# A change to a kernel

A Trainium2 kernel in raw Bass. Each change is traced through the code before it is run; then its result is given, and at the end why.

## The inputs

From the reference program:

~~~python
D_MODEL = 1024
BATCH = 1
SEQ = 512
DEPTH = 1
CHUNK = 64
SSD_HEADS = 16
SSD_HEAD_DIM = 64
SSD_INNER = SSD_HEADS * SSD_HEAD_DIM
SSD_GROUPS = 2
SSD_STATE = 128
SSD_CONV = 4
SSD_SCAN_CHUNK = CHUNK
CONV_DIM = SSD_INNER + 2 * SSD_GROUPS * SSD_STATE
SB_HEADS = 16
SB_HEAD_DIM = 64
SB_INNER = SB_HEADS * SB_HEAD_DIM
SB_BLOCK = 128
N_BRANCH = 2
IN_SIZES = (SSD_INNER, CONV_DIM, SSD_HEADS, SB_INNER, SB_INNER, SB_INNER, SB_INNER, N_BRANCH * D_MODEL)
IN_COLS = sum(IN_SIZES)
EPS = 1e-6
NSA_HEADS = 8
NSA_KV_GROUPS = 2
NSA_HEAD_DIM = 64
CMP_LEN = 32
CMP_STRIDE = 16
CMP_HIDDEN = 128
SLC_LEN = 64
N_SELECT = 16
WINDOW = 512
Q_BLOCK = 128
FORCE_SCORE = 1e4
HGRN_HEADS = 4
HGRN_KEY_DIM = 128
HGRN_VAL_DIM = 128
HGRN_CHUNK = 64
D_FF = -(-8 * D_MODEL // (3 * 256)) * 256
RMS_EPS = 1e-6
NSA_WIDTH = NSA_HEADS * NSA_HEAD_DIM
NSA_KV_WIDTH = NSA_KV_GROUPS * NSA_HEAD_DIM
HGRN_KEY_WIDTH = HGRN_HEADS * HGRN_KEY_DIM
HGRN_VAL_WIDTH = HGRN_HEADS * HGRN_VAL_DIM
def setup_inputs(seed=0):
    out = dict(first_inputs(seed))
    for name, value in second_inputs(seed + 1).items():
        if name != "x":
            out[name + "_2"] = value
    return out
def setup_inputs(seed=0):
    import zlib
    import numpy as np
    out = dict(_drawn_inputs(seed))
    spreads = {}
    factors = {'b_gate': 8.0,
     'd_skip': 2.67,
     'norm_mix_2': 6.008,
     'q_norm_2': 8.0,
     'k_norm_2': 8.0,
     'cmp_pos_k_2': 3.506,
     'hgrn_lb_logits_2': 3.363,
     'hgrn_o_norm_2': 8.0,
     'norm_ffn_2': 16.727,
     'cmp_pos_v_2': 6.54}
    for name, (base, spread) in spreads.items():
        noise = np.random.default_rng([zlib.crc32(name.encode()), seed]).standard_normal(out[name].shape)
        drawn = base * np.exp(spread * noise) if base else spread * noise
        out[name] = jnp.asarray(drawn.astype(out[name].dtype))
    for name, factor in factors.items():
        out[name] = (out[name] * factor).astype(out[name].dtype)
    return out
~~~

## The kernel

This version passes the check below. Parts that the changes do not touch are left out, as marked.

~~~python
from contextlib import ExitStack
import numpy as np
import concourse.bass as bass
from concourse import mybir
ALU = mybir.AluOpType
ACT = mybir.ActivationFunctionType
AX = mybir.AxisListType
F32 = mybir.dt.float32
F32R = mybir.dt.float32r
BF16 = mybir.dt.bfloat16
U8 = mybir.dt.uint8
P = 128
T = 512
D = 1024
NT = T // P
# ... lines 16 to 18 left out
HD = 64
# ... lines 20 to 24 left out
SH = 16
# ... lines 26 to 43 left out
def weave(*streams, weights=None):
    ends = [np.arange(1, len(s) + 1) for s in streams]
    if weights:
        ends[0] = np.cumsum(weights)
    keyed = [((ends[n][i] - 0.5) / ends[n][-1], n, i, x) for n, s in enumerate(streams) for i, x in enumerate(s)]
    return [x for *_, x in sorted(keyed, key=lambda k: k[:3])]
def plan():
    blocks, tiles, steps = [], [], []
    def tile(kind, i):
        tiles.append((kind, i))
        return len(tiles) - 1
# ... lines 55 to 61 left out
    def token(w, col, kind, half, src, k0=0, kn=NK):
# ... lines 63 to 89 left out
    for row in normed(["x"], gap=1):
        steps += row[::-1] if row[-1][0] != "turn" else row
    steps.append(("small", "dt", tile("dt_t", 0)))
    for j in range(XC // 2):
        block_ = feature("w_in", [(XBC0 + 256 * j, 256)], [("xbc", 2 * j), ("xbc", 2 * j + 1)], "AA")
        if j == 1:
            block_ = weave(block_, [("dt", i) for i in range(3)])
        steps += block_
        if j == 0:
            steps.append(("smallturn", "dt", tile("dt", 0)))
        if j == 2:
            steps.append(("ssd_decay",))
        if j >= 1:
            steps.extend([("xturn", 2 * j - 2), ("xturn", 2 * j - 1)])
    kq = []
    for name, c0 in (("k", K0), ("q", Q0)):
        for j in range(4):
            kq += feature("w_in", [(c0 + 256 * j, 256)], [(name, 2 * j), (name, 2 * j + 1)], "AA")
    steps += weave([("ssd", c, part) for c in range(NT) for part in range(5)], kq)
    for half in range(2):
# ... lines 110 to 116 stand in the diff
    steps += weave([("sb", u) for u in range(SH * NT)], gs)
    steps += [("sb", SH * NT + i) for i in range(SB_LAG + 1)]
    for j in range(4):
        steps += feature("w_in", [(ZS0 + 256 * j, 256)], [("z_sb", 2 * j), ("z_sb", 2 * j + 1)], "AA")
    for c in range(NK):
        steps += feature("gate_sb", [(G0 + D + P * c, P), (P * c, P)], [("gate2", c), ("y_sb", c)], "AB")
    for c in range(NK):
        steps.append(("merge", c))
# ... lines 125 to 127 left out
    steps += out1[:-8] + last_block(out1[-8:], rows_[:7])
    steps += kv[:2] + [("positions",)] + rows_[7] + kv[2:4] + rows_[8] + kv[4:5] + rows_[9] + kv[5:6] + rows_[10] + kv[6:]
    steps += feature("w_in_2", [(KC0, 256)], [("kcv", 0), ("kcv", 1)], "AA")
    steps.append(("pos",))
    qn = token("w_in_2", 0, "qn", 0, "A")
    steps += qn[:8] + last_block(qn[8:], normed(["qk"], ()))
    steps.append(("small", "gates", tile("gates_t", 0)))
    head = lambda h: feature("w_in_2", [(HQ0 + P * h, P), (HF0 + P * h, P)], [("hq", h), ("hf", h)], "AA")
    steps += weave([("compress", i) for i in range(4)] + [("qkturn", i, tile("turn_qk", i)) for i in range(6)], head(0))
    steps.append(("smallturn", "gates", tile("gates", 0)))
    steps += weave([("cmp", qt, i) for qt in range(NT) for i in range(3)], token("w_in_2", HI0, "hi", 0, "A"))
# ... lines 139 to 152 left out
        for half in range(2):
# ... lines 154 to 181 left out
    begun, done, ended, end = [], [], [], {}
# ... lines 183 to 203 left out
        end[g] = (who, count[who])
    bank, before = {}, {}
# ... lines 206 to 211 left out
        before[g] = last.get(bank[g])
# ... lines 213 to 250 left out
def plan_splits():
# ... lines 252 to 257 left out
    for s in STEPS:
# ... lines 259 to 266 left out
        if s[0] == "gemm":
            b = BLOCKS[s[1]]
            for j, k in sliced(b, s[2]):
                ts = [j] if b["form"] == "token" else range(NT)
                need[s[1], j, k] = max(last[b["srcs"][j], t, b["kb"] + k] for t in ts)
# ... lines 272 to 278 left out
class Columns:
    def __init__(self, spans):
        self.spans, self.width = {}, 0
        for name, n in spans:
            self.spans[name] = slice(self.width, self.width + n)
            self.width += n
    def at(self, name):
        return self.spans[name]
# ... lines 287 to 297 stand in the diff
LAST_DOWN = len(TILES) - 8
MERGE_AFTER = max(n for n, b in enumerate(BLOCKS) if b["w"] == "gate_sb")
TURNS = [s for s in SPLITS if s[0] in ("turn", "nsa")]
def block_of(kind):
# ... lines 302 to 305 left out
T_READY = [sum(s[0] == "tile" for s in PRODUCTS[:p + 1]) for p in range(len(PRODUCTS))]
def emit(nc, dram, spill, out):
    ctx = ExitStack()
    with ctx:
        def sb(name, shape, dt=F32):
            return ctx.enter_context(nc.sbuf_tensor(name, shape, dt))
        def sem(name):
            return ctx.enter_context(nc.semaphore(name))
        wraw = [sb(f"wraw{i}", [P, PIECE]) for i in range(2)]
        whi = [sb(f"whi{i}", [P, BLK], F32R) for i in range(2)]
        wlo = [sb(f"wlo{i}", [P, BLK], F32R) for i in range(2)]
        swraw = sb("swraw", [P, NK * 24])
        sw2 = sb("sw2", [P, NK * 48], F32R)
        halves_of_small = lambda cols: sw2[:, 0:2 * NK * cols].rearrange("p (a b c) -> p a b c", b=2, c=cols)
        small_by_chunk = lambda cols: swraw[:, 0:NK * cols].rearrange("p (a c) -> p a c", c=cols)
        a_hi, a_lo = sb("a_hi", [P, NK, T], F32R), sb("a_lo", [P, NK, T], F32R)
        b_hi, b_lo = sb("b_hi", [P, NK, T], F32R), sb("b_lo", [P, NK, T], F32R)
        ACTS = {"A": (a_hi, a_lo), "B": (b_hi, b_lo)}
        cst = sb("cst", [P, CST.width])
# ... lines 325 to 338 stand in the diff
            if len(shape) == 3:
                v = v.rearrange("p (a b c) -> p a b c", b=shape[1], c=shape[2])
            return v
        used = [0]
# ... lines 343 to 347 left out
        ident = cst[:, CST.at("ident")]
# ... lines 349 to 354 left out
        identb = cstb[:, CSTB.at("ident")]
        strict = cstb[:, CSTB.at("strict")]
        after = cstb[:, CSTB.at("after")]
        def V(name, i=0, n=1):
            a = VEC.at(name).start
            return vec[:, a + i:a + i + n]
# ... lines 361 to 366 left out
        xdd = mem(56, [D])
        sc = mem(60, [2, P])
        ee = mem(61, [2, 4, P])
# ... lines 370 to 375 stand in the diff
        craw = mem(0, [2, T])
        cacc = mem(48, [2, T])
        csig = mem(52, [2, T])
# ... lines 379 to 396 left out
        qt_ = mem(8, [NT, 512])
        kcf = mem(48, [2, T])
        kc2 = mem(24, [2, 2, T])
# ... lines 400 to 405 stand in the diff
        cpT = mem(10, [NT, 2, P])
        vcd = mem(14, [2, 4, HD])
        hid = mem(52, [2, 2, 32])
# ... lines 409 to 413 left out
        np_ = [mem(kb, [2, T]) for kb in (24, 28, 60)]
# ... lines 415 to 418 left out
        hset = [[mem(kb, [T]) for kb in kbs] for kbs in ((72, 74, 76, 78), (4, 6, 8, 78))]
        hqk = [[mem(kb, [T]) for kb in kbs] for kbs in ((80, 86), (84, 82))]
# ... lines 421 to 447 left out
        s_w = [sem(f"s_w{i}") for i in range(2)]
        s_sw = sem("s_small_weights")
        s_cst, s_ident = sem("s_constants"), sem("s_identity")
        s_tri, s_hg = sem("s_decays_spread"), sem("s_hgrn_gated")
        s_x = [sem(f"s_x{t}") for t in range(NT)]
        s_row = {name: sem("s_row_" + name) for name in ROWS}
        s_yz, s_spill, s_back = sem("s_gated"), sem("s_residual_stored"), sem("s_residual_back")
        s_kc2, s_pos, s_posr = sem("s_kc_spread"), sem("s_positions_hidden"), sem("s_positions_read")
        s_hi, s_lo = sem("s_weights_hi"), sem("s_weights_lo")
        s_shi, s_slo = sem("s_small_hi"), sem("s_small_lo")
        s_blk, s_tile = sem("s_block_used"), sem("s_tile_summed")
        s_end = {"V": sem("s_tile_read_v"), "S": sem("s_tile_read_s")}
        s_split = sem("s_chunk_split")
        s_round = sem("s_chunk_rounded")
        s_sg = sem("s_sigmoid")
        s_conv, s_csig, s_cx = sem("s_conv"), sem("s_conv_sigmoid"), sem("s_conv_silu")
        s_aux = sem("s_aux_summed")
        s_auxend = {"V": sem("s_aux_read_v"), "S": sem("s_aux_read_s")}
        s_ss, s_rec, s_rt, s_norm = sem("s_squares"), sem("s_mean"), sem("s_root"), sem("s_normed")
        s_dt, s_dte, s_ex = sem("s_dt"), sem("s_dt_exp"), sem("s_decays")
        s_xd = sem("s_x_dt")
# ... lines 469 to 475 stand in the diff
        s_out = sem("s_stored")
        s_hid4, s_hidz = sem("s_hidden_repeated"), sem("s_hidden_zero")
        s_late, s_hc = sem("s_late_constants"), sem("s_hgrn_constants")
        s_hid, s_gelu, s_kc, s_kct, s_kcr, s_vcd = (sem("s_hidden"), sem("s_gelu"), sem("s_kc"), sem("s_kc_turned"),
                                                    sem("s_kc_read"), sem("s_vc_ready"))
        s_cqk, s_cs, s_ce, s_cp, s_ctr, s_cpt = (
            sem("s_cmp_logits"), sem("s_cmp_shifted"), sem("s_cmp_exp"), sem("s_cmp_weights"), sem("s_cmp_turned"),
            sem("s_cmp_wT"))
        s_nqk, s_nmx, s_np, s_nw, s_ntr, s_npt, s_npv, s_nm = (
            sem("s_nsa_logits"), sem("s_nsa_max"), sem("s_nsa_exp"), sem("s_nsa_weights"), sem("s_nsa_turned"),
            sem("s_nsa_wT"), sem("s_nsa_summed"), sem("s_nsa_out"))
        s_nf, s_pads = sem("s_nsa_factors"), sem("s_nsa_pads_zero")
        s_hlb, s_hlev = sem("s_lower"), sem("s_hgrn_operands")
# ... lines 489 to 494 left out
        def width(n):
            return BLOCKS[n]["kn"] * sum(c for _, c in BLOCKS[n]["spans"])
        def piece(n, i):
            return slice(PIECE * i, min(PIECE * i + PIECE, width(n)))
# ... lines 499 to 511 left out
        def end_sem(kind):
            who, n = end_of(kind)
            return s_end[who], n
# ... lines 515 to 523 left out
        def _(sp):
            by_token = lambda ap: ap.rearrange("(a p) d -> p a d", p=P)
            for t in range(NT):
                if t == 2:
                    sp.dma_start(cst[:, :], dram["cst"]).then_inc(s_ident, 16)
                    sp.dma_start(rows["x"], dram["norm_pre"]).then_inc(s_row["x"], 16)
                sp.dma_start(xt[:, t, :], by_token(dram["x"])[:, t, :]).then_inc(s_x[t], 16)
            sp.dma_start(swraw[:, 0:NK * SH], dram["w_dt"]).then_inc(s_sw, 16)
            for n in range(NB):
# ... lines 533 to 544 left out
                if n == LATE:
                    sp.wait_ge(s_pv, SH * NT)
# ... lines 547 to 570 left out
            for half in range(2):
                for t in range(NT):
                    sp.wait_ge(*ended(LAST_DOWN + 4 * half + t))
# ... lines 574 to 577 left out
        def _(pe):
            def mm(o, lhsT, rhs, start, stop, **kw):
                return nc.tensor.matmul(o, lhsT, rhs, start=start, stop=stop, **kw)
# ... lines 581 to 623 left out
            def turn(name, t, half, g):
                src = {"x": xt, "y": xs, "mix": xn, "hgrn": mixt, "ffn": xn}[name]
                if (name, t, half) == ("x", 0, 0):
                    pe.wait_ge(s_ident, 16)
# ... lines 628 to 643 left out
            def small_turn(kind, g, cols):
                pe.wait_ge(*end_sem(kind + "_t"))
# ... lines 646 to 665 left out
            def compress(i):
# ... lines 667 to 687 left out
                if i == 3:
                    pe.wait_ge(s_norm, norm_no("kc", 0))
                    nc.tensor.transpose(bank[4][:, 0:32], kcn[0:32, :], ident[0:32, 0:32]).then_inc(s_kct, 1)
# ... lines 691 to 712 left out
            def nsa(u):
# ... lines 714 to 751 left out
                if u < UNITS:
# ... lines 753 to 761 left out
                    if kend <= 256:
                        ps = bank[BANK_LOGITS + u % 2][:, 0:2 * kend].rearrange("p (a b) -> p a b", b=kend)
                        mm(ps, qT[:, r, P * qt:P * qt + P], kpad[g][:, :, 0:kend], True, False)
                        mm(ps[:, :, kend - P:kend], identb, after.unsqueeze(1).to_broadcast([P, 2, P]), False, True)                            .then_inc(s_nqk, 2)
                    else:
                        for b in range(2):
                            ps = nsa_logits(u, b)
                            mm(ps, qT[:, r, P * qt:P * qt + P], kpad[g][:, b, 0:kend], True, False)
                            mm(ps[:, kend - P:kend], identb, after, False, True).then_inc(s_nqk, 1)
# ... lines 771 to 822 left out
            def ssd_decay():
# ... lines 824 to 826 left out
                mm(ps[:, 64:128], ones, adt, True, True).then_inc(s_aux, 1)
            def ssd(c, part):
# ... lines 829 to 846 left out
                if part < 4:
                    pe.wait_ge(s_cst, 32)
                    ps = free_aux(("decay", c, part))
                    mm(ps[:, :], identb, after.unsqueeze(1).to_broadcast([P, 4, P]), True, False)
                    n = 4 * c + part
                    pe.wait_ge(s_tri, n + 1)
                    mm(ps[:, :], ones_r, b_hi[:, n % 4, :], False, False)
                    mm(ps[:, :], ones_r, b_lo[:, n % 4, :], False, True).then_inc(s_aux, 1)
                    if part >= 1:
                        y_diag(part - 1)
                if part == 4:
                    if c > 0:
                        pe.wait_ge(s_st, 2 * c)
                        for g in range(2):
                            ps = free_aux(("y_off", c, g))
                            mm(ps[:, :], bct[:, 2 + g, ts], state[:, g, :], True, True).then_inc(s_aux, 1)
                    y_diag(3)
                    if c < NT - 1:
                        pe.wait_ge(s_xd, 2 * c + 2)
                        for g in range(2):
                            ps = free_aux(("state", c, g))
                            mm(ps[:, :], btok[:, c, P * g:P * g + P], xdd[:, 512 * g:512 * g + 512], True, True)\
                                .then_inc(s_aux, 1)
            def stick(u):
                if u < SH * NT:
                    h, qt = divmod(u, NT)
                    kend = P * (qt + 1)
# ... lines 874 to 885 stand in the diff
                    pe.wait_ge(s_wgt, v + 1)
                    if v >= 1:
                        pe.wait_ge(s_wT, v)
                    for kb in range(v % NT + 1):
                        last = nc.tensor.transpose(bank[BANK_WT][:, P * kb:P * kb + P], sb_w[:, v % 3, P * kb:P * kb + P], ident)
                    last.then_inc(s_tr, 1)
                v = u - SB_LAG - 1
                if 0 <= v < SH * NT:
                    h, qt = divmod(v, NT)
                    pair = slice(P * (h // 2), P * (h // 2) + P)
# ... lines 896 to 898 left out
                    for kb in range(qt + 1):
                        last = mm(bank[BANK_O][:, P * (v % 4):P * (v % 4) + P], vt[:, kb, pair],
                                  sb_wT[:, v % 2, P * kb:P * kb + P], kb == 0, kb == qt)
                    last.then_inc(s_pv, 1)
            for s in STEPS:
# ... lines 904 to 907 left out
                if s[0] == "small":
                    small_block(s[1], s[2], SH if s[1] == "dt" else 24)
# ... lines 910 to 934 left out
        def _(act):
# ... lines 936 to 941 left out
            def round_weights(n, i):
# ... lines 943 to 948 left out
                A(whi[n % 2][:, cols], wraw[i][:, 0:cols.stop - cols.start], ACT.Copy).then_inc(s_hi, 1)
            def round_small(kind):
# ... lines 951 to 955 left out
                A(halves_of_small(cols)[:, :, 0, :], small_by_chunk(cols), ACT.Copy).then_inc(s_shi, 1)
# ... lines 957 to 971 left out
            def tile(g):
# ... lines 973 to 977 left out
                if kind == "xbc":
                    if i >= 2:
                        act.wait_ge(s_conv, i - 1)
                    A(craw[:, i % 2, :], ps[:, :], ACT.Copy).then_inc(s_end["S"], 1)
# ... lines 982 to 989 left out
                if kind in ("z_sb", "ff_up"):
# ... lines 991 to 993 left out
                    A(b_hi[:, c, :], tt[:, p % 2, :], ACT.Copy).then_inc(s_tround, 1)
                if kind == "kv":
# ... lines 996 to 999 left out
                    A(vpad[:, i[0], :, P:P + HD], src[:, :, 1, HD:P], ACT.Copy).then_inc(s_end["S"], 1)
                if kind == "qn":
                    A(qt_[:, i[0], :], ps[:, :], ACT.Copy).then_inc(s_end["S"], 1)
                if kind == "kcv":
                    A(kcf[:, i, :], ps[:, :], ACT.Copy).then_inc(s_end["S"], 1)
                    if i == 1:
                        act.wait_ge(*ended(g))
                        for g_ in range(NG):
                            for later in range(2):
                                act.dma_start(kc2[HD * later:HD * later + HD, :, g_, 0:T - later],
                                              kcf[HD * g_:HD * g_ + HD, :, later:T]).then_inc(s_kc2, 16)
                if kind == "hi":
                    A(hit[:, i[0], :], ps[:, :], ACT.Copy).then_inc(s_end["S"], 1)
                if kind == "k":
                    A(kf[:, i, :], ps[:, :], ACT.Copy).then_inc(s_end["S"], 1)
                if kind == "q":
                    A(qf[:, i, :], ps[:, :], ACT.Copy).then_inc(s_end["S"], 1)
                if kind == "v":
                    t, half = i
                    A(vt[:, t, 512 * half:512 * half + 512], ps[:, :], ACT.Copy).then_inc(s_end["S"], 1)
                if kind == "out1":
                    t, half = i
# ... lines 1022 to 1024 left out
                    link(A(sgt[:, 0, :], ps[:, :], ACT.Square, accum_out=sso[:, 2 * t + half:2 * t + half + 1]))
# ... lines 1026 to 1031 left out
            def norm(name, t):
# ... lines 1033 to 1041 left out
                if name == "y":
                    for g in range(2):
                        cols = slice(512 * g, 512 * g + 512)
                        last = A(junk[:, t, cols], src[:, t, cols], ACT.Square, accum_out=nss[name][:, 2 * t + g:2 * t + g + 1])
                    last.then_inc(s_ss, 1)
                elif name in SQUARED:
                    A(junk[:, t, :], src[:, t, :], ACT.Square, accum_out=nss[name][:, t:t + 1]).then_inc(s_ss, 1)
            def turn(name, t, half, g):
# ... lines 1050 to 1055 stand in the diff
                    act.wait_ge(s_qk, u + 1)
                    if u >= 2:
                        act.wait_ge(s_wgt, u - 1)
                    ps = bank[BANK_LOGITS + u % 2]
                    f0 = 516 * (u % 2)
                    if u < 2:
# ... lines 1062 to 1067 stand in the diff
                    act.wait_ge(s_tr, v + 1)
                    if v >= 2:
                        act.wait_ge(s_pv, v - 1)
                    A(sb_wT[:, v % 2, 0:kend], bank[BANK_WT][:, 0:kend], ACT.Copy).then_inc(s_wT, 1)
            def dt_part(i):
                if i == 1:
                    act.wait_ge(s_dte, 1)
                    A(t64[1], t64[1], ACT.Exp).then_inc(s_ex, 1)
                    A(aexp, V("a_log", 0, SH), ACT.Exp).then_inc(s_ex, 1)
# ... lines 1077 to 1082 left out
            def compress(i):
# ... lines 1084 to 1091 left out
                if i == 3:
                    act.wait_ge(s_kct, 1)
                    A(kcT, bank[4][:, 0:32], ACT.Copy, scale=V("k_norm", 0)).then_inc(s_kcr, 1)
            def cmp(qt, i):
# ... lines 1096 to 1098 left out
                if i == 2:
                    act.wait_ge(s_ctr, qt + 1)
                    A(cpT[:, qt, :, :], bank[5][:, 0:256].rearrange("p (a b) -> p a b", b=P), ACT.Copy).then_inc(s_cpt, 1)
            def nsa(u):
                def read_turned(v, b):
# ... lines 1104 to 1109 left out
                    if kend <= 256:
                        A(npT[:, :, 0:kend], bank[BANK_WT][:, 0:2 * kend].rearrange("p (a b) -> p a b", b=kend), ACT.Copy)                            .then_inc(s_npt, 2)
                    else:
                        A(npT[:, b, 0:kend], bank[BANK_WT][:, 0:kend], ACT.Copy).then_inc(s_npt, 1)
# ... lines 1114 to 1131 left out
            for s in STEPS:
                if s == ("apply", "x", NT - 1):
                    round_small("dt")
                if s[0] == "small":
# ... lines 1136 to 1144 left out
                    A(small_t[s[1]][0:cols, :], bank[BANK[s[2]]][0:cols, :], ACT.Copy).then_inc(s_end["S"], 1)
# ... lines 1146 to 1151 left out
                if s[0] == "pos":
                    round_small("gates")
                    act.wait_ge(s_pos, 1)
                    A(posr[0:1, :], bank[5][0:1, 0:2 * P], ACT.Copy).then_inc(s_posr, 1)
                if s[0] == "qkturn":
                    i, g = s[1:]
                    act.wait_ge(s_tile, DONE[g])
                    if i < 4:
                        A(qT[:, i, :], bank[BANK[g]][:, :], ACT.Copy, scale=V("q_norm")).then_inc(s_end["S"], 1)
# ... lines 1161 to 1186 left out
                if s[0] == "xturn":
# ... lines 1188 to 1190 left out
                    A(dst, bank[4 + AUX.slot(("xturn", c))][:, :].rearrange("p (a b) -> p a b", b=P), ACT.Copy)\
# ... lines 1192 to 1197 left out
                if s[0] == "ssd" and s[2] < 4:
# ... lines 1199 to 1203 left out
                        act.wait_ge(s_yd, n_ - 1)
                    for i in range(4):
                        col = SH * c + 4 * j + i
# ... lines 1207 to 1212 stand in the diff
                    c = s[1]
                    if c == 0:
                        act.wait_ge(*used_by_pe(MERGE_AFTER))
                        act.wait_ge(s_mg, NK)
                    A(a_hi[:, c, :], mg[:, c, :], ACT.Copy).then_inc(s_tround, 1)
        @block.vector
        def _(dve):
# ... lines 1220 to 1230 left out
            def rest_of_weights(n, i):
# ... lines 1232 to 1235 left out
                v.tensor_tensor(wlo[n % 2][:, cols], wraw[i][:, 0:cols.stop - cols.start], f32(whi[n % 2][:, cols]),
                                ALU.subtract).then_inc(s_lo, 1)
            def rest_of_small(kind):
                dve.wait_ge(s_shi, 1 if kind == "dt" else 2)
                cols = SH if kind == "dt" else 24
                v.tensor_tensor(halves_of_small(cols)[:, :, 1, :], small_by_chunk(cols), f32(halves_of_small(cols)[:, :, 0, :]),
                                ALU.subtract).then_inc(s_slo, 1)
# ... lines 1243 to 1262 left out
            def tile(g):
# ... lines 1264 to 1271 left out
                if kind == "z":
                    t, half = i
# ... lines 1274 to 1278 left out
                    dve.wait_ge(s_yz, 4 * half + t + 1)
                    dve.sem_inc(s_end["V"], 1)
# ... lines 1281 to 1286 left out
                        v.tensor_tensor(mg[:, i, :], ps[:, :], sg, ALU.mult).then_inc(s_end["V"], 1)
# ... lines 1288 to 1291 left out
                        dve.sem_inc(s_end["V"], 1)
# ... lines 1293 to 1295 left out
                    dve.sem_inc(s_end["V"], 1)
# ... lines 1297 to 1311 left out
                    dve.sem_inc(s_end["V"], 1)
# ... lines 1313 to 1316 left out
                if kind in ("out2", "down"):
                    t, half = i if kind == "out2" else (i[0], i[1][1])
# ... lines 1319 to 1322 left out
                    v.tensor_tensor(x, x, ps[:, :], ALU.add).then_inc(s_end["V"], 1)
# ... lines 1324 to 1327 left out
                    dve.sem_inc(s_end["V"], 1)
                if kind == "ff_up":
# ... lines 1330 to 1334 left out
                    dve.sem_inc(s_end["V"], 1)
                    dve.wait_ge(s_tround, p + 1)
                    v.tensor_tensor(b_lo[:, i[1], :], tt[:, p % 2, :], f32(b_hi[:, i[1], :]), ALU.subtract).then_inc(s_split, 1)
                if kind == "z_sb":
# ... lines 1339 to 1341 left out
                    if i == 0:
                        dve.wait_ge(s_tr, SH * NT)
                        dve.wait_ge(s_o, SH * NT)
                    link(v.tensor_tensor(sgt[:, k % 2, :], ps[:, :], sgt[:, k % 2, :], ALU.mult))
                    v.tensor_tensor(tt[:, p % 2, :], qf[:, i, :], sgt[:, k % 2, :], ALU.mult).then_inc(s_t, 1)
                    dve.wait_ge(s_t, T_READY[p])
                    dve.sem_inc(s_end["V"], 1)
                    dve.wait_ge(s_tround, p + 1)
                    v.tensor_tensor(b_lo[:, i, :], tt[:, p % 2, :], f32(b_hi[:, i, :]), ALU.subtract).then_inc(s_split, 1)
            def norm(name, t):
# ... lines 1352 to 1357 left out
                elif name in SQUARED:
                    dve.wait_ge(s_ss, sum(x[0] in SQUARED for x in NORMS[:norm_no(name, t)]))
# ... lines 1360 to 1412 left out
            def split_turned(s, dst, chunks, t, bank_):
# ... lines 1414 to 1416 left out
                v.tensor_tensor(lo[:, chunks, ts], bank_[:, :].rearrange("p (a b) -> p a b", b=P), f32(hi[:, chunks, ts]),
                                ALU.subtract).then_inc(s_split, 1)
# ... lines 1419 to 1421 left out
            def compress(i):
                if i == 0:
                    v.memset(hid, 0.0).then_inc(s_hidz, 1)
                    dve.wait_ge(s_gelu, 2)
                    for g in range(NG):
                        v.tensor_copy(hid4[:, g, :, :], hid[:, 1, g, :].unsqueeze(1).to_broadcast([P, 4, 32])).then_inc(s_hid4, 1)
# ... lines 1428 to 1436 left out
            def cmp(qt, i):
# ... lines 1438 to 1441 left out
                if i == 0:
# ... lines 1443 to 1451 left out
                    v.tensor_tensor(n3, n3, mx.unsqueeze(2).to_broadcast([P, NH, NCMP]), ALU.subtract).then_inc(s_cs, 1)
                if i == 1:
# ... lines 1454 to 1456 left out
                    if qt == 0:
                        dve.wait_ge(*end_sem("gates"))
                    link(v.tensor_tensor(sm, sm, gate, ALU.mult))
                    link(v.tensor_scalar(sm, sm, cmask[:, qt, 31:32], None, ALU.mult))
                    v.tensor_tensor(s3, s3, sm.unsqueeze(2).to_broadcast([P, NH, 32]), ALU.mult).then_inc(s_cp, 1)
# ... lines 1462 to 1549 left out
                    dve.sem_inc(s_end["V"], 1)
# ... lines 1551 to 1560 left out
            def dt_end():
                dve.wait_ge(s_ex, 3)
                link(v.tensor_tensor(dt_, t64[0], t64[1], ALU.add))
                v.scalar_tensor_tensor(adt.rearrange("p (a b) -> p a b", b=SH), dt_.rearrange("p (a b) -> p a b", b=SH),
                                       -1.0, aexp.unsqueeze(1).to_broadcast([P, NT, SH]), ALU.mult, ALU.mult).then_inc(s_dt, 1)
# ... lines 1566 to 1577 left out
                dve.sem_inc(s_auxend["V"], 1)
# ... lines 1579 to 1581 left out
            def ssd(c, part):
# ... lines 1583 to 1586 left out
                    dve.sem_inc(s_auxend["V"], 1)
                if part < 4:
                    dve.wait_ge(s_auxend["S"], AUX.ends[AUX.at[("decay", c, part)]][1])
                    e = ee[:, part % 2, :, :]
                    v.tensor_tensor(e, e, sc[:, part // 2, :].unsqueeze(1).to_broadcast([P, 4, P]), ALU.mult).then_inc(s_attn, 1)
                if part == 4:
# ... lines 1593 to 1598 left out
                            dve.sem_inc(s_auxend["V"], 1)
# ... lines 1600 to 1609 left out
                    if c < NT - 1:
                        for g in range(2):
# ... lines 1612 to 1616 left out
                            if c > 0:
                                ins = v.tensor_tensor(state[:, g, :], state[:, g, :], ps, ALU.add)
                            else:
                                ins = v.tensor_copy(state[:, g, :], ps)
# ... lines 1621 to 1630 stand in the diff
                        v.memset(zeros, 0.0).then_inc(s_zero, 1)
                        dve.wait_ge(s_zero, 1)
                        v.memset(zerob[:, :], 0.0).then_inc(s_zero, 1)
                    dve.wait_ge(s_sig, u + 1)
# ... lines 1635 to 1638 left out
                    v.tensor_tensor_scan(w[:, ::-1], fail[:, ::-1], zeros.to_broadcast([P, kend]), 1.0, ALU.mult, ALU.add)\
                        .then_inc(s_scan, 1)
                o = u - SB_LAG - 1
                if 0 <= o:
                    h, qt = divmod(o, NT)
                    rows_ = slice(HD * (h % 2), HD * (h % 2) + HD)
                    dve.wait_ge(s_pv, o + 1)
                    v.tensor_copy(qf[rows_, h // 2, P * qt:P * qt + P], bank[BANK_O][rows_, P * (o % 4):P * (o % 4) + P]).then_inc(s_o, 1)
            for s in STEPS:
# ... lines 1648 to 1653 left out
                if s[0] == "turn":
                    split_turned(s, FILLS[s[1]], slice(4 * s[3], 4 * s[3] + 4), s[2], bank[BANK[s[4]]])
# ... lines 1656 to 1660 left out
                if s[0] == "pos":
                    v.tensor_scalar(V("q_norm"), V("q_norm"), SCALE, None, ALU.mult)
                    v.tensor_tensor(lbs, V("lower", 0, 4), V("lower", 4, 4), ALU.subtract).then_inc(s_hlb, 1)
# ... lines 1664 to 1680 left out
                if s[0] == "hout":
                    read(s[1], LEVELS)
                if s[0] == "ssd_decay":
# ... lines 1684 to 1689 stand in the diff
                    c = s[1]
                    dve.wait_ge(s_tround, PRODUCTS.index(s) + 1)
                    v.tensor_tensor(a_lo[:, c, :], mg[:, c, :], f32(a_hi[:, c, :]), ALU.subtract).then_inc(s_split, 1)
        @block.gpsimd
        def _(pool):
            g_ = nc.gpsimd
            h16 = lambda ap: ap.rearrange("p (a b) -> p a b", b=HD)
            def decays(n):
# ... lines 1698 to 1700 left out
                    pool.wait_ge(s_aux, AUX.at[("decay", (n - 4) // 4, (n - 4) % 4)] + 1)
                for part_, a_ in ((b_hi, adt_hi), (b_lo, adt_lo)):
                    last = g_.tensor_tensor(part_[:, n % 4, :].rearrange("p (a b) -> p a b", b=P),
# ... lines 1704 to 1715 stand in the diff
                if s[0] == "ssd" and s[2] == 0:
                    c = s[1]
                    bc = lambda t: t[:, SH * c:SH * c + SH].unsqueeze(2).to_broadcast([P, SH, HD])
# ... lines 1719 to 1724 left out
                    g_.tensor_tensor(h16(xdt[:, c % 2, :]), h16(xs[:, c, :]), bc(dt_), ALU.mult).then_inc(s_xd, 1)
                    if 1 <= c:
                        pool.wait_ge(s_st, 2 * c)
                    if c < NT - 1:
                        g_.tensor_tensor(h16(xdd), h16(xs[:, c, :]), bc(dtend), ALU.mult).then_inc(s_pc, 1)
                        pool.wait_ge(s_pc, c + 1)
                    pool.wait_ge(s_xd, 2 * c + 1)
                    g_.tensor_tensor(h16(xs[:, c, :]), h16(xs[:, c, :]), V("d_skip", 0, SH).unsqueeze(2).to_broadcast([P, SH, HD]),
                                     ALU.mult).then_inc(s_xd, 1)
                if s[0] == "pos":
                    pool.wait_ge(s_norm, norm_no("mix", NT - 1))
                    g_.memset(vpad[:, :, :, HD:P], 0.0).then_inc(s_pads, 1)
                    g_.memset(kpad[0], 0.0).then_inc(s_pads, 1)
                    g_.memset(kpad[1], 0.0).then_inc(s_pads, 1)
                if s[0] == "nsa" and 1 <= s[1] <= UNITS:
                    u = s[1] - 1
                    w = np_[u % 3][:, :, 0:P * (u // NH + 1)]
                    pool.wait_ge(s_nf, u + 1)
                    g_.tensor_tensor(w, w, f2[:, 2 * (u % 2):2 * (u % 2) + 2].unsqueeze(2).to_broadcast(list(w.shape)), ALU.mult)\
                        .then_inc(s_nw, 1)
# ... lines 1745 to 1755 stand in the diff
def lay_out(x, norm_pre, w_in, b_gate, conv_w, conv_b, dt_bias, a_log, d_skip, ssd_norm, w_ssd_proj, w_sb_proj,
            w_out, norm_post, norm_mix_2, w_in_2, q_norm_2, k_norm_2, cmp_pos_k_2, cmp_pos_v_2, cmp_k_w1_2, cmp_k_w2_2,
            cmp_v_w1_2, cmp_v_w2_2, hgrn_lb_logits_2, hgrn_o_norm_2, w_out_2, norm_ffn_2, w_gate_up_2, w_down_2):
    order = np.arange(2 * NH * HD)
    order[:NH * HD] = order[:NH * HD].reshape(NG, 4, HD).transpose(1, 0, 2).reshape(-1)
    w = {"w_in": (w_in[0],), "gate_ssd": (w_in[0], w_ssd_proj[0]), "gate_sb": (w_in[0], w_sb_proj[0]), "w_out": (w_out[0],),
         "w_in_2": (w_in_2[0],), "w_out_2": (w_out_2[0][order],), "w_gate_up": (w_gate_up_2[0],), "w_down": (w_down_2[0],)}
    blk = np.zeros((NB, P, BLK), w_in.dtype)
    for n, b in enumerate(BLOCKS):
        src = w[b["w"]]
        parts = []
        for i, (c0, cn) in enumerate(b["spans"]):
            m = src[min(i, len(src) - 1)]
            parts.append(m[P * b["k0"]:P * (b["k0"] + b["kn"]), c0:c0 + cn].reshape(b["kn"], P, cn))
        joined = np.concatenate(parts, axis=2).transpose(1, 0, 2).reshape(P, -1)
        blk[n, :, :joined.shape[1]] = joined
    cols = lambda a: a.reshape(-1, P).T
    rows = lambda a: np.broadcast_to(a.reshape(1, -1), (P, a.size))
    vec = np.empty((P, VEC.width), x.dtype)
    conv = conv_w[0].reshape(TAPS, XC, P).transpose(2, 1, 0).reshape(P, XC * TAPS)
# ... lines 1776 to 1782 stand in the diff
        vec[:, VEC.at(name)] = v
    cst = np.empty((P, CST.width), np.float32)
    i, j = np.arange(P)[:, None], np.arange(P)[None, :]
    cst[:, CST.at("ident")] = i == j
    cst[:, CST.at("tri")] = i <= j
    cst[:, CST.at("ones")] = 1.0
    bf = mybir.dt.np(BF16)
    cstb = np.empty((P, CSTB.width), bf)
    cstb[:, CSTB.at("ident")] = i == j
    cstb[:, CSTB.at("strict")] = np.where(j < i, 0.0, NEG)
    cstb[:, CSTB.at("after")] = np.where(i <= j, 0.0, NEG)
    small = lambda m, c0, n: m[:, c0:c0 + n].reshape(NK, P, n).transpose(1, 0, 2).reshape(P, NK * n)
    w1 = lambda m: m[0].reshape(CL // 2, P, P).transpose(1, 0, 2).reshape(P, CL // 2 * P)
    cst2 = np.zeros((P, CST2.width), x.dtype)
    cst2[:, CST2.at("w2")] = np.concatenate([cmp_k_w2_2[0], cmp_v_w2_2[0]], axis=1)
    cst2[:, CST2.at("pos")] = np.concatenate([m[0].reshape(CL // 2, P).T for m in (cmp_pos_k_2, cmp_pos_v_2)], axis=1)
    cst2[:, CST2.at("one")] = 1.0
    cst2[:, CST2.at("heads")] = i // 32 == np.arange(4)[None, :]
    upto = np.where(j <= i, 0.0, NEG).astype(bf)
    token = np.arange(T).reshape(NT, P).T[:, :, None]
    ends = (CS * np.arange(32) + CL - 1)[None, None, :]
    cmask = np.where(ends <= token, 0.0, NEG).astype(np.float32)
    cmask[:, :, 31] = (token >= CL - 1)[:, :, 0]
    halves = np.zeros((P, 6, 256), np.float32)
    t = np.arange(T)
# ... lines 1808 to 1828 left out
~~~

## The check

Each version is built for the chip and then run in the instruction-level simulator with its race detector on. The run must end, and the outputs must be finite and agree with the reference within bounds. A version can fail by a data race, a semaphore race, a deadlock, NaN or inf, wrong values, a read of memory that it has not written, or a refusal by the build. The simulator fills memory that was never written with NaN and refuses most reads of bytes that still belong to an earlier tile. The race detector takes semaphore waits and drains, with what follows from them, as order. Queue order serves between TensorE's matmuls and transposes, except in the row-tile case below; on another engine it does not order a compute instruction's write after an earlier compute instruction's read, whatever the distance. It also counts as data races, when nothing orders them, two engines on one PSUM bank and 32-partition quadrant, reads included; two matmuls from different row tiles of one tiling mode into one bank and quadrant; and two Pool instructions in which different Q7 cores both read or both write the same 16 partitions, the cores being counted from each operand's start partition. A wait on an engine's compute instruction covers its earlier compute instructions. Most reads of SBUF or PSUM bytes last written under another tensor's name are refused, padding included.

## Change 1, to the kernel above

~~~diff
--- before.py
+++ after.py
@@ -110,7 +110,7 @@
         steps += token("w_in", Z0 + 512 * half, "z", half, "A")
     vs = token("w_in", V0, "v", 0, "A") + token("w_in", V0 + 512, "v", 1, "A")
     ys = normed(["y"])
-    steps += weave(sum(ys, []), vs[:24]) + vs[24:]
+    steps += weave(sum(ys, []), vs[:24]) + vs[24:28] + [("stack",)] + vs[28:]
     gs = []
     for c in range(NK):
         gs += feature("gate_ssd", [(G0 + P * c, P), (P * c, P)], [("gate", c), ("y_ssd", c)], "AB")
@@ -287,11 +287,11 @@
 CST = Columns([("ident", P), ("tri", P), ("ones", P)])
 CSTB = Columns([("ident", P), ("strict", P), ("after", P)])
 VEC = Columns([("b_gate", 16), ("conv_w", 48), ("conv_b", 12), ("dt_bias", 16), ("a_log", 16), ("d_skip", 16),
-               ("q_norm", 1), ("k_norm", 3), ("lower", 8), ("half", 2),
+               ("q_norm", 1), ("k_norm", 3), ("lower", 8),
                ("fold_dt", SH), ("fold_gates", 24)])
 CST2 = Columns([("w2", 2 * HD), ("pos", CL), ("heads", 4), ("one", 64)])
 CMASK0 = 484
-ARENA = 22528
+ARENA = 24576
 STAT = 628
 BANK_LOGITS, BANK_WT, BANK_O = 4, 6, 7
 LATE = min(n for n, b in enumerate(BLOCKS) if TILES[b["tiles"][0]][0] == "z_sb") + 1
@@ -325,14 +325,12 @@
         cstb = sb("cstb", [P, CSTB.width], BF16)
         vec = sb("vec", [P, VEC.width])
         zerob = sb("zerob", [P, 2], BF16)
-        spare = sb("spare", [P, 2048])
-        qz = spare[:, 0:2 * T].rearrange("p (a b) -> p a b", b=T)
-        vpad = spare[:, 0:NT * 6 * HD].rearrange("p (a b c) -> p a b c", b=2, c=3 * HD)
         stat = sb("stat", [P, STAT])
         arena = sb("arena", [P, ARENA])
-        def mem(kb, shape):
+        rounded_arena = nc.alloc_sbuf_tensor_at("rounded_arena", [P, ARENA], F32R, offset=nc.sbuf_base - 4 * ARENA)
+        def mem(kb, shape, of=arena):
             n = int(np.prod(shape))
-            v = arena[:, int(kb * 256):int(kb * 256) + n]
+            v = of[:, int(kb * 256):int(kb * 256) + n]
             assert kb * 256 + n <= ARENA, (kb, shape)
             if len(shape) == 2:
                 v = v.rearrange("p (a b) -> p a b", b=shape[1])
@@ -370,6 +368,14 @@
         ytmp = mem(65, [2, 512])
         kf = mem(72, [NK, T])
         qf = mem(0, [NK, T])
+        q_hilo = mem(88, [2, T], rounded_arena)
+        k_lo = mem(92, [2, T], rounded_arena)
+        def k_hihi(h):
+            i = h // 2
+            kb = (30, 28, 30)[h] if h < 3 else 72 + 2 * (i - 1) if h % 2 else 28 if i == 2 else 72 + 2 * (i - 3)
+            return mem(kb, [T], rounded_arena)
+        def head_rows(h):
+            return slice(HD * (h % 2), HD * (h % 2) + HD), slice(HD * (1 - h % 2), HD * (1 - h % 2) + HD)
         vt = mem(32, [NT, D])
         junks = {"x": mem(0, [NT, D]), "y": mem(52, [NT, D])}
         rows = {"x": mem(64, [D]), "y": mem(48, [D]), "mix": mem(80, [D]), "ffn": mem(0, [D])}
@@ -400,6 +406,7 @@
         w1 = [mem(56, [CL // 2, P]), mem(72, [CL // 2, P])]
         qn_ = mem(32, [NT, 4, P])
         qT = mem(40, [4, T])
+        vpad = mem(88, [NT, 2, 3 * HD])
         kpad = [mem(64, [2, T]), mem(0, [2, T])]
         sq_ = mem(52, [512])
         cs_ = [mem(8 + i, [NH, 32]) for i in range(2)]
@@ -469,7 +476,7 @@
         s_attn, s_yd, s_y, s_st = sem("s_ssd_attn"), sem("s_y_diag"), sem("s_y_read"), sem("s_state")
         s_qk, s_sig, s_scan, s_wgt = sem("s_logits"), sem("s_sb_sigmoids"), sem("s_sb_products"), sem("s_sb_weights")
         s_tr, s_wT, s_pv, s_o = sem("s_sb_turned"), sem("s_sb_wT"), sem("s_sb_summed"), sem("s_sb_out")
-        s_qz = sem("s_query_padded")
+        s_khi, s_klo, s_kz = sem("s_stacks_rounded"), sem("s_stacks_rest"), sem("s_stacks_zero")
         s_t, s_tround, s_mg = sem("s_product"), sem("s_product_rounded"), sem("s_merged")
         s_res, s_zero = sem("s_residual"), sem("s_zero")
         s_vc, s_ac, s_pc = sem("s_vector_chain"), sem("s_scalar_chain"), sem("s_pool_chain")
@@ -874,12 +881,15 @@
                     if u >= 2:
                         pe.wait_ge(s_sig, u - 1)
                     if qt == 0:
-                        pe.wait_ge(s_qz, h + 1)
+                        pe.wait_ge(s_khi, 3 * (h + 1))
+                        pe.wait_ge(s_klo, 2 * (h + 1))
                     ps = bank[BANK_LOGITS + u % 2]
                     if u == 0:
                         pe.wait_ge(*end_sem("v"))
                         need_split(max(SPLITS.index(x) for x in SPLITS if x[:2] == ("turn", "y")) + 1)
-                    mm(ps[:, 0:kend], qz[:, h % 2, P * qt:P * qt + P], kf[:, h // 2, 0:kend], True, False)
+                    queries = q_hilo[:, h % 2, P * qt:P * qt + P]
+                    mm(ps[:, 0:kend], queries, k_hihi(h)[:, 0:kend], True, False)
+                    mm(ps[:, 0:kend], queries, k_lo[:, h % 2, 0:kend], False, False)
                     mm(ps[:, kend - P:kend], identb, strict, False, True).then_inc(s_qk, 1)
                 v = u - SB_LAG
                 if 0 <= v < SH * NT:
@@ -1050,6 +1060,17 @@
                 act.wait_ge(s_tile, DONE[g])
                 A(ACTS[FILLS[name]][0][:, 4 * half:4 * half + 4, P * t:P * t + P],
                   bank[BANK[g]][:, :].rearrange("p (a b) -> p a b", b=P), ACT.Copy).then_inc(s_round, 1)
+            def stack(h, i):
+                own, other = head_rows(h)
+                if h >= 2 and i == 0:
+                    act.wait_ge(s_qk, NT * (h - 1))
+                    act.wait_ge(s_klo, 2 * (h - 1))
+                if i == 0:
+                    A(k_hihi(h)[own, :], kf[own, h // 2, :], ACT.Copy).then_inc(s_khi, 1)
+                if i == 1:
+                    A(k_hihi(h)[other, :], kf[own, h // 2, :], ACT.Copy).then_inc(s_khi, 1)
+                if i == 2:
+                    A(q_hilo[own, h % 2, :], qf[own, h // 2, :], ACT.Copy).then_inc(s_khi, 1)
             def stick(u):
                 if u < SH * NT:
                     kend = P * (u % NT + 1)
@@ -1062,6 +1083,8 @@
                         act.wait_ge(s_zero, 1)
                     A(sb_sig[:, u % 2, 0:kend], ps[:, 0:kend], ACT.Sigmoid, scale=SCALE)
                     A(sb_fail[:, f0 + 512 - kend:f0 + 512], ps[:, 0:kend], ACT.Sigmoid, scale=-SCALE).then_inc(s_sig, 1)
+                    if u % NT < 3 and u // NT + 1 < SH:
+                        stack(u // NT + 1, u % NT)
                 v = u - SB_LAG
                 if 0 <= v < SH * NT:
                     kend = P * (v % NT + 1)
@@ -1207,6 +1230,10 @@
                         last = A(ee[:, j % 2, i, :], bank[4 + AUX.slot(key)][:, P * i:P * i + P], ACT.Exp,
                                  bias=acs_n[:, col:col + 1])
                     last.then_inc(s_auxend["S"], 1)
+                if s[0] == "stack":
+                    act.wait_ge(*end_sem("q"))
+                    for i in range(3):
+                        stack(0, i)
                 if s[0] == "sb":
                     stick(s[1])
                 if s[0] == "merge":
@@ -1621,10 +1648,21 @@
                             ins.then_inc(s_st, 1)
                             dve.wait_ge(s_st, 2 * c + g + 1)
                             dve.sem_inc(s_auxend["V"], 1)
+            def stack(h, i):
+                own, other = head_rows(h)
+                if i == 0:
+                    dve.wait_ge(s_khi, 3 * h + 1)
+                    v.tensor_tensor(k_lo[own, h % 2, :], kf[own, h // 2, :], f32(k_hihi(h)[own, :]), ALU.subtract).then_inc(s_klo, 1)
+                else:
+                    dve.wait_ge(s_khi, 3 * h + 3)
+                    v.tensor_tensor(q_hilo[other, h % 2, :], qf[own, h // 2, :], f32(q_hilo[own, h % 2, :]), ALU.subtract)\
+                        .then_inc(s_klo, 1)
             def stick(u):
                 if u < SH * NT:
                     kend = P * (u % NT + 1)
                     f0 = 516 * (u % 2)
+                    if u % NT in (1, 3) and u // NT + 1 < SH:
+                        stack(u // NT + 1, u % NT // 2)
                     if u == 0:
                         for i in range(2):
                             v.memset(sb_fail[:, 516 * i + 512:516 * i + 513], 1.0)
@@ -1684,6 +1722,11 @@
                     ssd_decay()
                 if s[0] == "ssd":
                     ssd(s[1], s[2])
+                if s[0] == "stack":
+                    dve.wait_ge(*end_sem("q"))
+                    dve.wait_ge(s_kz, 1)
+                    for i in range(2):
+                        stack(0, i)
                 if s[0] == "sb":
                     stick(s[1])
                 if s[0] == "merge":
@@ -1704,12 +1747,9 @@
                                             tri.unsqueeze(1).to_broadcast([P, 4, P]),
                                             f32(a_[:, 4 * n:4 * n + 4]).unsqueeze(2).to_broadcast([P, 4, P]), ALU.mult)
                 last.then_inc(s_tri, 1)
-            def pad_query(h):
-                if h >= 2:
-                    pool.wait_ge(s_qk, NT * (h - 1))
-                g_.tensor_scalar(qz[:, h % 2, :], qf[:, h // 2, :], V("half", h % 2), None, ALU.mult).then_inc(s_qz, 1)
             for s in STEPS:
                 if s[0] == "ssd_decay":
+                    g_.memset(k_lo, 0.0).then_inc(s_kz, 1)
                     decays(0)
                 if s[0] == "ssd" and s[2] < 4 and 4 * s[1] + s[2] + 1 < 4 * NT:
                     decays(4 * s[1] + s[2] + 1)
@@ -1745,11 +1785,6 @@
                 if s[0] == "sb" and s[1] < SH * NT:
                     u = s[1]
                     kend = P * (u % NT + 1)
-                    if u == 0:
-                        pool.wait_ge(*end_sem("q"))
-                        pad_query(0)
-                    if u % NT == 0 and u // NT + 1 < SH:
-                        pad_query(u // NT + 1)
                     pool.wait_ge(s_scan, u + 1)
                     w = sb_w[:, u % 3, 0:kend]
                     g_.tensor_tensor(w, w, sb_sig[:, u % 2, 0:kend], ALU.mult).then_inc(s_wgt, 1)
@@ -1776,7 +1811,7 @@
     for name, v in dict(b_gate=cols(b_gate[0]), conv_w=conv, conv_b=cols(conv_b[0]),
                         dt_bias=rows(dt_bias[0]), a_log=rows(a_log[0]),
                         d_skip=rows(d_skip[0]),
-                        q_norm=np.tile(q_norm_2[0].reshape(HD, 1), (2, 1)), k_norm=np.tile(k_norm_2[0].T, (2, 1)), half=np.arange(P)[:, None] // HD == np.arange(2)[None, :],
+                        q_norm=np.tile(q_norm_2[0].reshape(HD, 1), (2, 1)), k_norm=np.tile(k_norm_2[0].T, (2, 1)),
                         fold_dt=(np.arange(P)[:, None] % SH == np.arange(SH)[None, :]),
                         fold_gates=(np.arange(P)[:, None] % 24 == np.arange(24)[None, :]),
                         lower=np.concatenate([cols(hgrn_lb_logits_2[0]), cols(hgrn_lb_logits_2[1])], axis=1)).items():
~~~

### Trace

1. The hunks in order.
 - plan: a `("stack",)` step enters the v stream after `vs[24:28]`.
 - VEC: loses `half` (2 columns). ARENA goes from 22528 to 24576 floats (88 to 96 KiB).
 - `spare` (2048 floats) goes. `rounded_arena` (F32R) is laid over `arena`, and `mem` gains `of`.
 - New views: `q_hilo` at 88..92, `k_lo` at 92..96, `k_hihi(h)` at 28, 30 or inside `kf`. `vpad` moves to 88..94.
 - Semaphores: `s_qz` out; `s_khi`, `s_klo`, `s_kz` in.
 - PE: one fp32 logits matmul becomes two F32R ones. ACT and DVE gain `stack`.
 - Pool: gains a memset of `k_lo` and loses `pad_query` with its waits. `lay_out` drops `half`.

2. Space. Arena grows by 2048·4 = 8192 bytes, `spare` frees 8192, `vec` shrinks by 8. The total does not grow. The alias starts at `nc.sbuf_base - 4 * ARENA`, evaluated right after arena's allocation. 4·24576 = 98304 is a multiple of 32, so with the base at arena's end it lands on arena's start. `k_lo` ends at 96·256 = 24576, exactly inside the assert.

3. Arithmetic. For even h, own rows are 0:64 and other rows 64:128. `q_hilo` holds q_hi in own and q − q_hi in other. `k_hihi` holds k_hi in both halves, so the first matmul gives q_hi·k_hi + q_lo·k_hi. `k_lo` holds k − k_hi in own and zeros in other, so the second adds q_hi·k_lo. Only q_lo·k_lo is missing, which is second order. The slot is h % 2 and own rows also go by h % 2, so DVE never overwrites the zero half. Values agree.

4. Operand legality. ACT copies 64 partitions from start 64 to 0 or back, on quadrant boundaries. DVE's subtract for `q_hilo[other]` has both SBUF inputs at own's start, so they share a quadrant. F32R outputs come from ACT Copy and DVE subtract, as for `whi` and `wlo`. The logits group mixes F32R with bf16, as the decay group does. kend ≤ 512 fits one bank. The new form is the Pool `memset` on an F32R view; the Trainium skill does not say anything against that dtype for a memset. It stays a small risk.

5. Do the `k_hihi` slots collide? By hand: h=0→30, 1→28, 2→30, 3→72, 4→28, 5→74, 6→72, 7→76, 8→74, 9→78, 10→76, 11→80, 12→78, 13→82, 14→80, 15→84. No head shares with its predecessor. Head h is written while h−1 is multiplied, and ACT first waits `s_qk >= NT * (h - 1)`, so heads 0..h−2 are done. Head 6 on 72 needs head 3 finished; the wait is 20, covering heads 0..4.

6. Does overwriting `kf` lose keys? Head 3 writes chunk 0, source of heads 0 and 1. ACT waits `s_klo >= 4`, both rests of heads 0 and 1. DVE's second rest waited `s_khi >= 3h+3`, so ACT's own reads are ordered too. Head 5 writes chunk 1 after `s_klo >= 8` (heads 2, 3 done). Head 15 writes chunk 6 after 28 (heads 0..13). Chunk 7 is never overwritten. Even heads from 6 reuse chunks already dead.

7. Do 28..32 hold live data? The `xs`, `mg` and `sb_*` placements are in left-out lines. Sizes give a hint. `qf`, `vt` and `kf` take 48 of the old 88 KiB. A 16 KiB `mg` at 16..32 would put chunks 6 and 7 at 28 and 30, written late in the gate stream, while heads 0..4 end at u = 19. That fits the odd order 30, 28, 30, 72, 28, but it is not shown. If `mg` is there, DVE writes those chunks after sigmoid waits for u well past 19, which follow PE's reads. If `xs` lies there, ACT has already copied every y turn out of PSUM by the stack step, so PE's reads of it have finished.

8. `q_hilo` and `k_lo` reuse. ACT writes `q_hilo[own]` of head h after its `i == 0` wait covered PE's reads and DVE's rests of h−2. DVE writes `k_lo` after `s_khi >= 3h+1` and `q_hilo[other]` after 3h+3, both behind that wait. Heads 0 and 1 use fresh slots. `k_lo`'s memset precedes DVE's `s_kz` wait, and PE gets it through `s_klo`. Zero rows are therefore written, under `rounded_arena`, before the read.

9. `qf` is overwritten with outputs. At DVE step u, output o = u − SB_LAG − 1 belongs to a head below the one being stacked, and touches that head's own rows. DVE waits `s_pv >= o+1`, behind PE's waits on `s_khi` and `s_klo`, so both engines' reads of those queries are ordered.

10. Counts and deadlock. Head 0: the stack step gives khi 3 and klo 2; PE at u=0 wants 3 and 2. Head 1: ACT at u=0,1,2 raises khi to 6; DVE at u=1 wants 4 (ACT gave it at u=0) and at u=3 wants 6. PE at u=4 wants 6 and 4. ACT at u=4 (h=2, i=0) wants qk 4, already passed, and klo 2. Last: head 15 is stacked at u=56..59, PE at u=60 wants 48 and 32; 16·3 and 16·2 match. DVE's rest at u=4h−1 stands before its sigmoid wait and needs nothing PE does at 4h. No cycle appears.

11. First reads in the stack step. `act.wait_ge(*end_sem("q"))` waits on ACT's own evacuations, k tiles before q tiles, which orders its read after write. DVE waits the same.

12. Removed Pool waits. `end_sem("q")` and the qz order also ordered PE after Pool's ssd work. The last decay raises `s_tri` to 16, which PE's ssd waits for. The last `xs` product raises `s_xd`; DVE's y part that would consume it is left out, and PE's y-turn wait follows. Pool at u=0 still waits `s_scan`. Nothing printed is exposed.

13. `vpad` at 88..94 covers `q_hilo` and half of `k_lo`. Pool's pad memset waits the last mix norm, which follows out1, itself behind z_sb and all sb matmuls. ACT's `kv` copies come after mix-dependent tiles. The middle comes from Pool and both outer parts from ACT, all named `arena`, so PE reads fully rewritten bytes. Bytes 72..86 pass to `w1`, behind `s_pv >= SH * NT` if its load is there, and to later buffers. `kc2` leaves column 511 unwritten in the shifted half, but the last tap, 16·30 + 30 = 510, does not reach it.

14. Weighing. No certain fault was found. The riskiest new access is ACT writing `k_hihi` over `kf` at h=3, closed by `act.wait_ge(s_klo, 2 * (h - 1))`. What remains open is the unseen tenants of 28..32, the alias allocation and the F32R memset. The forecast is a pass.

Verdict before the run: it passes the check (chance of passing: 77 in 100).

### Result

The version was refused by the build.

~~~text
AssertionError: memset: ap has dtype dt.float32r, which MEMSET cannot write (the compiler back end fails NEFF generation with NCC_IXCG864, an ISA check); memset a float32 bitcast of the access pattern instead, ap.bitcast(dt.float32), which fills it with the constant's float32 bits (a float32r matmul truncates the low 12 mantissa bits of whatever the tile holds)
  line 1861, in kernel: emit(nc, dram, spill, out)
  line 1736, in emit: @block.gpsimd
  line 1752, in _: g_.memset(k_lo, 0.0).then_inc(s_kz, 1)
~~~

## Trying a fix

The message refuses a memset whose access pattern has dtype float32r, at line 1752 in the Pool block: `g_.memset(k_lo, 0.0).then_inc(s_kz, 1)`. The change adds that line. `k_lo = mem(92, [2, T], rounded_arena)` inherits F32R from `rounded_arena`, and MEMSET cannot write that dtype. Step 4 named this operation only as a small risk. A repair must write the same zeros as float32 while staying under the name `rounded_arena`, because PE reads the unwritten rows through that tensor; a memset through `arena` would leave bytes last written under another name. The message's bitcast supplies this, and zero survives the truncation of its low 12 bits. The other printed memsets on `arena` views, such as `vpad` and `kpad`, are float32.

~~~diff
--- before.py
+++ after.py
@@ -1750,5 +1750,5 @@
             for s in STEPS:
                 if s[0] == "ssd_decay":
-                    g_.memset(k_lo, 0.0).then_inc(s_kz, 1)
+                    g_.memset(k_lo.bitcast(F32), 0.0).then_inc(s_kz, 1)
                     decays(0)
                 if s[0] == "ssd" and s[2] < 4 and 4 * s[1] + s[2] + 1 < 4 * NT:
~~~

The memset now sees float32 over the same 4096 bytes per partition, so the refusal should go. The bitcast should keep the tensor's name, as the `f32(...)` reads elsewhere suggest. No count, wait or space total moves: `s_kz` still reaches 1 before DVE's first rest. The remaining risk is whatever the build stop hid, chiefly the alias allocation and the unseen tenants of 28 to 32 KiB, so a pass is likely but not certain. Chance of passing: 80 in 100.

The patched version passed the check.

The run confirms that the build accepts the memset through the float32 bitcast and that the whole version passes the check; it was not run on a chip. The patch cures the fault and gives up nothing. "A repair must write the same zeros as float32" is too strong: printed ACT copies and `tensor_tensor` subtracts write float32r. That `f32(...)` keeps the name was inferred from its printed uses; its definition is left out.

## Why change 1 failed

What decides the case is the output dtype of the one opcode: MEMSET has no float32r form, by the builder's own message, which cites an ISA check of the compiler back end. Before the change the query operand was padded by a Pool `tensor_scalar` into float32 `spare`, so its zeros needed no memset. Nothing was simulated for the refused version, so its waits and values were not run.

On a chip. The build refuses this version, so no program exists and nothing reaches a chip.

The trace in hindsight. Step 4 went wrong. It singled out the right operation, then let it pass as "a small risk" because nothing it had read spoke against that dtype. Silence was taken as permission. Step 8 then counted the zero rows as written, and step 14 kept the F32R memset as an open point under a forecast of a pass, while it ranked ACT's write over `kf` as the riskiest new access.

The printed code gave a warning. Its other printed memsets write `hid`, `vpad`, `kpad`, `zeros`, `zerob` and `sb_fail`: those whose allocation is printed are float32 or bf16, and the build accepted all of them in the version before the change. In the printed lines its float32r tiles are filled by ACT copies or by `tensor_tensor`. So the memset on `rounded_arena` paired an opcode with an output dtype in a way that no printed line had used, and the step listed it as new without weighing that.

The patched version passed with the slots, the semaphore values and `vpad` at 88 to 94 unchanged, so the deciding counts of steps 2, 5, 6, 10 and 13 hold.

To carry over. When a change makes a buffer float32r, check each instruction that writes it by opcode as well as by engine: the build refuses a memset with a float32r output. The message offers a memset through a float32 bitcast of the same view, which fills it with the constant's float32 bits, and the one of zero was accepted here.
